# A change to a kernel

A Trainium2 kernel in raw Bass. Each change is traced through the code before it is run; then its result is given, and at the end why.

## The inputs

From the reference program:

~~~python
D_MODEL = 1024
BATCH = 1
SEQ = 1024
DEPTH = 1
N_MEM = 256
D_FF = 2816
D_POOL = 512
POOL_WINDOWS = (2, 4, 8, 16)
N_POOL_GROUPS = len(POOL_WINDOWS)
POOL_GROUP = D_POOL // N_POOL_GROUPS
D_SSM = 256
SSM_GROUP = 16
N_SSM_GROUPS = D_SSM // SSM_GROUP
SSM_STATE = 64
N_XHEADS = 4
XHEAD_DIM = D_MODEL // N_XHEADS
D_IN = D_POOL + D_SSM + 2 * D_MODEL
EPS = 1e-6
kernel_name = "hybrid_pool_s5_gated_encoder_layer"
~~~

The reference program's inputs, by name, type and shape:

~~~text
x: float32 [1, 1024, 1024]
mem: float32 [1, 256, 1024]
ffn1_norm: float32 [1, 1024]
ffn1_w_gate: float32 [1, 1024, 2816]
ffn1_w_up: float32 [1, 1024, 2816]
ffn1_w_down: float32 [1, 2816, 1024]
mix_norm: float32 [1, 1024]
w_in: float32 [1, 1024, 2816]
pool_w: float32 [1, 4, 128, 128]
pool_scale: float32 [1, 512]
w_pool_proj: float32 [1, 512, 1024]
ssm_a_re: float32 [1, 2, 16, 64]
ssm_a_im: float32 [1, 2, 16, 64]
ssm_log_dt: float32 [1, 2, 16]
ssm_b_re: float32 [1, 2, 16, 64, 16]
ssm_b_im: float32 [1, 2, 16, 64, 16]
ssm_c_re: float32 [1, 2, 16, 16, 64]
ssm_c_im: float32 [1, 2, 16, 16, 64]
ssm_d: float32 [1, 256]
w_glu_val: float32 [1, 256, 1024]
w_glu_gate: float32 [1, 256, 1024]
w_mix_out: float32 [1, 1024, 1024]
xattn_norm: float32 [1, 1024]
mem_norm: float32 [1, 1024]
w_q: float32 [1, 1024, 1024]
w_kv: float32 [1, 1024, 2048]
w_xo: float32 [1, 1024, 1024]
ffn2_norm: float32 [1, 1024]
ffn2_w_gate: float32 [1, 1024, 2816]
ffn2_w_up: float32 [1, 1024, 2816]
ffn2_w_down: float32 [1, 2816, 1024]
final_norm: float32 [1024]
~~~

## The kernel

This version passes the check below. Parts that the changes do not touch are left out, as marked.

~~~python
import numpy as np
import concourse.bass as bass
from concourse import mybir
from contextlib import ExitStack
F32 = mybir.dt.float32
F32R = mybir.dt.float32r
ALU = mybir.AluOpType
ACT = mybir.ActivationFunctionType
AX = mybir.AxisListType.X
P = 128
D = 1024
L = 1024
KT = D // P
HALF = 512
F_FF = 2816
FT = F_FF // P
# ... lines 17 to 23 left out
S = 64
# ... lines 25 to 32 left out
KP, FP, MP = KT // 2, FT // 2, KT // 2
# ... lines 34 to 53 left out
DN = (((0,), 0, (((0, 1), 1), ((1, 1), 1)), 2),
# ... lines 55 to 59 left out
      ((1, 3, -1), 2, (((0, 0), 1),), 6))
ACT_CHUNKS = ((0, 2), (2, 4), (4, 6), (6, 8), (8, 10))
DN_TARGETS = [sum(len(x[2]) for x in DN[:k]) for k in range(len(DN) + 1)]
DN_N = len(DN) * FP
DN_STEPS, DN_BANKS, DN_EVACS = len(DN) * (FP - 1), len(DN) * MP, DN_TARGETS[-1] * MP
LAST_STEPS, LAST_SUMS, LAST_SPREAD, LAST_ROOT = 4, 2, 2, 73
LAST_ODD, LAST_ODD_ADDS = (58, 59, 60, 62), (63, 64, 66)
LAST_EVEN, LAST_EVEN_ADDS = (67, 68), (71, 72)
SECOND_BY = ("dve",) * 6 + ("pool",) * 2
DVE_SECOND, POOL_SECOND = ([m for m in range(KT) if SECOND_BY[m] == by] for by in ("dve", "pool"))
TURNED_FIRST, EVEN_FIRST = (1, 3, 5, 7), (0, 2, 4, 6)
ODD_FIRST = (1, 3, 5, 7, 0, 2, 4, 6)
SUMS_AT, SPREAD_AT = (1, 2), (2, 0)
def bank_ring(f):
    uses = []
    for n in range(FT):
        for i in range(7):
            if f == 0:
                uses += [("turn", TURN_AT.index((n, i)))] if (n, i) in TURN_AT else []
                uses += [("kern", KERN_AT.index((n, i)))] if (n, i) in KERN_AT else []
# ... lines 80 to 82 left out
    uses += [("dn", s, mp) for s in range(len(DN)) for mp in range(MP)]
    return uses
RING_USES = [bank_ring(f) for f in range(2)]
BANK_AT = [{use: k for k, use in enumerate(uses)} for uses in RING_USES]
class Tally:
    def __init__(self, sem):
        self.sem, self.n = sem, 0
    def add(self, k=1):
        self.n += k
        return self.n
    def at(self, back=0):
        return self.n - back
class Pass:
    def __init__(self, kind, key, halves, raw):
        self.kind, self.key, self.halves, self.raw = kind, key, halves, raw
        self.landed, self.load_after, self.after, self.part = [], 0, [], 0
# ... lines 99 to 110 left out
def weight_plan():
# ... lines 112 to 114 left out
    at = units = unit_hi = high = sums = 0
    def take(kind, key, count, raw, low_by="pool"):
# ... lines 117 to 120 left out
        op.after = [holder[h].release for h in op.halves if holder[h]]
# ... lines 122 to 128 left out
        after = sorted({x for r in raw for x in last_read[r] if x})
        for r in raw:
            landed[r] += 16 * loads
        return after, [(r, landed[r]) for r in raw]
# ... lines 133 to 142 left out
    def ffn(f):
# ... lines 144 to 159 left out
        for s, (w, *_) in enumerate(DN):
            for kp in range(FP):
                r = (first + (kp // 2 if s == 0 else (FP + 1) // 2 + (s - 1) * FP + kp)) % 4
                part = kp % 2 if s == 0 else 0
# ... lines 164 to 183 left out
def build(nc, a):
    ctx = ExitStack()
    with ctx:
        def sem(name):
            return ctx.enter_context(nc.semaphore(name))
# ... lines 189 to 203 left out
        stat, norm, mem_rows = tensors(ctx, [("stat", [P, 2, 4, 4], F32), ("norm", [P, 4, L // P], F32),
# ... lines 205 to 263 left out
        d_act = scratch("d_act", (len(DN), FP, P, HALF))
        s_w_used, s_gstep, s_dstep, s_dbank = (sem(n) for n in ("w_used", "gu_op_done", "dn_step_done", "dn_bank_done"))
        released = {"used": s_w_used, "gstep": s_gstep, "dstep": s_dstep, "dbank": s_dbank}
# ... lines 267 to 281 left out
        s_msq, s_total, s_fac, s_fsp, s_mg, s_mn, s_xn = (sem(n) for n in
# ... lines 283 to 288 left out
            ("f_written", "kernels_done", "kernels_copied", "kernels_final"))
        s_rot, s_trig = sem("rotation_ready"), sem("rotation_functions_done")
        s_hspill, s_hload, s_pw, s_sst, s_uld = (sem(n) for n in
            ("h_spilled", "h_reloaded", "pool_w_loaded", "s_stored", "u_loaded"))
        s_step = [sem("ssm_step_loaded0"), sem("ssm_step_loaded1")]
        s_yst, s_yld = [sem("y_stored0"), sem("y_stored1")], sem("y_loaded")
        s_k_in, s_v_in = [sem("k_loaded0"), sem("k_loaded1")], [sem("v_loaded0"), sem("v_loaded1")]
# ... lines 296 to 301 stand in the diff
        s_prob, s_mixed = sem("probabilities_normalised"), sem("mixed_hi_written")
        s_tile, s_xf, s_xd, s_xt_hi, s_xt_lo, s_xb_hi, s_xb_lo, s_sq, s_sqadd = (sem(n) for n in
            ("x_tile_final", "x_scaled", "x_blocks_summed", "t_hi_written", "t_lo_written", "b_hi_written",
             "b_lo_written", "squared", "squares_added"))
        s_diag, s_spread, s_rn = sem("diag_written"), sem("norm_spread"), sem("norm_kept")
        s_gcopy, s_gadd, s_gate, s_silu, s_act, s_actst, s_act_g, s_gstore = (sem(n) for n in
            ("gu_bank_copied", "gu_bank_added", "gate_scaled", "silu_written", "act_written", "act_stored",
             "act_in_gate_written", "act_in_gate_stored"))
        s_acts = [[sem(f"acts_loaded{b}_{c}") for c in range(len(ACT_CHUNKS))] for b in range(4)]
        s_xre, s_a_hi, s_a_lo, s_dev = (sem(n) for n in ("x_reloaded", "act_hi_written", "act_lo_written", "dn_bank_added"))
        s_bgo, s_bhi, s_bsq, s_badd = (sem(n) for n in ("h_tiles_final", "next_hi_written", "h_squared", "h_squares_added"))
# ... lines 313 to 330 left out
        def raw_part(op, k):
            return raw_half(op.raw[0])[:, (op.part + k) * HALF:(op.part + k + 1) * HALF]
# ... lines 333 to 337 left out
        def act_home(s, kp):
            if kp == FP - 1:
                if DN[s][3] == 6:
                    return prep[:, 2 * KP * HALF:3 * KP * HALF].rearrange("p (k x) -> p k x", k=KP), 2
                t, c = ((acc[:], 0), (f_g[:, 0], 0), (acc[:], 1), (f_g[:, 0], 1), (sq[:], 0), (sq[:], 1))[DN[s][3]]
                return t.rearrange("p (c x) -> p c x", c=2), c
            where = (((xb_hi, 0), (xb_lo, 0), (xb_hi, 1)), ((xb_lo, 1), (xb_hi, 2), (xb_lo, 2)),
                     ((xt_lo, 0), (xt_lo, 1), (xt_lo, 2)), ((xt_hi, 0), (xt_hi, 1), (xt_hi, 2)))[DN[s][1]][kp // 4]
# ... lines 346 to 358 left out
        def ffn_bank(f, *use):
            r = BANK_AT[f][use] % 8
            pair = (finished["pairs", f] + 2 * f + r // 2) % 4
            return ps[pair if f else FIRST_PAIRS[pair]][:, r % 2]
# ... lines 363 to 365 left out
        dn_evacs = lambda f, s: DN_EVACS * f + MP * DN_TARGETS[s + 1]
# ... lines 367 to 415 left out
        def last_squares(q, c):
            a, b = slice(0, HALF), slice(HALF, L)
            return (f_g[:, 0, a], f_g[:, 0, b], rn[:, b], (rn[:, a], sq[:, b])[1 - c])[q]
# ... lines 419 to 425 left out
        def turned_bank(t):
            return ffn_bank(1, "dn", len(DN) - 1, t)
# ... lines 428 to 432 left out
        def _(pe):
# ... lines 434 to 449 left out
            def wait_low(op):
                by, count = op.low
                pe.wait_ge(s_w_low[by], count)
# ... lines 453 to 457 left out
            def take_pair():
                k = prod.n + taken[0]
                if k >= 4:
                    pe.wait_ge(s_free, prod.at(4 - 1 - taken[0]))
# ... lines 462 to 471 left out
            HALVES = [(lambda t, c=c: t[:, c, :], lambda x, c=c: x[:, c * HALF:(c + 1) * HALF]) for c in range(2)]
            def product(whi, wlo, xhi, xlo, tiles, t0=0, each=None, order=None):
                pair = take_pair()
                order = order or range(tiles)
                for k in order:
                    if each:
                        each()
                    three(pair, whi[:, t0 + k], wlo[:, t0 + k], xhi[:, k], xlo[:, k], k == order[0], k == order[-1],
                          HALVES, done=(k == order[-1]))
# ... lines 481 to 506 left out
            def ffn(f):
                finished["pairs", f] = prod.n
                def wait_bank(*use):
                    k = BANK_AT[f][use]
                    if k < 8:
# ... lines 512 to 515 left out
                        else:
                            pe.wait_ge(s_free, prod.at(2) if k < 4 else prod.n)
                        return
                    before = RING_USES[f][k - 8]
                    if before[0] == "dn":
                        s, mp = before[1:]
                        pe.wait_ge(s_dev, dn_evacs(f, s - 1) + (mp + 1) * len(DN[s][2]))
# ... lines 523 to 583 left out
                for n in range(1, FT):
                    for i, name in enumerate(GU_ORDER):
# ... lines 586 to 597 left out
                        if f == 1 and (n, i) == SPREAD_AT:
                            pe.wait_ge(s_diag, 1)
                            pe.wait_ge(s_xdiag, 2)
                            for c in range(2):
                                at = slice(c * HALF, (c + 1) * HALF)
# ... lines 603 to 608 left out
                        for kp in range(KP):
                            gu_pass(op, ffn_bank(f, "gu", n, i), kp)
                def dn_pass(op, d, mp):
                    s, kp = d // FP, d % FP
                    bank = ffn_bank(f, "dn", s, mp)
# ... lines 614 to 616 left out
                    mm(bank, w_hi[:, h, mp], ahi, kp == 0, False)
                    mm(bank, w_hi[:, h, mp], alo, False, False)
                    mm(bank, w_lo[:, h, mp], ahi, False, end,
                       signal=s_dbank if end else s_dstep if mp == MP - 1 else None)
                apart = DN_N - LAST_STEPS if f else DN_N
                for d in range(apart):
# ... lines 623 to 625 left out
                    for mp in range(MP):
                        if d % FP == 0:
                            wait_bank("dn", d // FP, mp)
                        dn_pass(op, d, mp)
                if f:
                    ops = [next(passes) for _ in range(LAST_STEPS)]
                    for mp in range(MP):
                        if mp == LAST_SPREAD:
                            last_spread(1)
                        for op, d in zip(ops, range(apart, DN_N)):
                            if mp == 0 and d == apart + LAST_SUMS:
                                last_sums(1)
                            if mp == 0:
                                wait_low(op)
                                pe.wait_ge(s_a_lo, DN_N * f + d + 1)
                            dn_pass(op, d, mp)
            def last_sums(c):
                if c == 0:
                    pe.wait_ge(s_scaled, len(TURNED_FIRST))
                    turn_out(0)
                pe.wait_ge(s_dev, dn_evacs(1, 5))
                pe.wait_ge(s_total, 4 - c)
                for t in range(HALF // P):
                    ins = nc.tensor.matmul(last_bank(c, 0)[:, t:t + 1], acc[:, c * HALF + t * P:c * HALF + (t + 1) * P],
# ... lines 650 to 658 stand in the diff
            def turn_out(t):
                pe.wait_ge(s_dev, dn_evacs(1, 5) + t + 1)
                for j in range(MP):
                    ins = nc.tensor.transpose(turned_bank(t)[:, j * P:(j + 1) * P], h[:, 2 * j + 1, t * P:(t + 1) * P], ident[:])
                ins.then_inc(s_oturn, 1)
            def last_spread(c):
# ... lines 665 to 667 left out
                pe.wait_ge(s_fac, 4 - c)
                if c == 0:
                    for t in range(HALF // P):
                        ins = nc.tensor.matmul(last_bank(0, 1)[:, t * P:(t + 1) * P], norm[:, 2, t:t + 1].to_broadcast([P, P]),
# ... lines 672 to 676 left out
            def wait_banks(f, s):
                pe.wait_ge(s_dev, dn_evacs(f, s))
            def turn_quarter(k, wait_bank):
                wait_bank("turn", k)
                pe.wait_ge(s_ee, k // 4 + 1)
                for j in range(4):
                    ins = nc.tensor.transpose(ffn_bank(0, "turn", k)[:, j * P:(j + 1) * P],
                                              ee_quarter(k)[:, j].rearrange("p e x -> p (e x)"), ident[:])
                ins.then_inc(s_turned, 1)
            def half_kernels(k, wait_bank):
# ... lines 687 to 689 left out
                for q in range(2):
                    for j in range(4):
                        c = 4 * half + j
                        ins = nc.tensor.matmul(ffn_bank(0, "kern", k)[2 * HG * j:2 * HG * (j + 1), 0:P],
# ... lines 694 to 714 left out
            for k in range(KT):
                w = kv_weights(k)
                pe.wait_ge(s_mg, k + 1)
                for t in range(2):
                    for c in range(2):
                        ins = nc.tensor.matmul(ps[t][:, c], mem_g[:, k, t * P:(t + 1) * P],
                                               w[:, c * HALF:(c + 1) * HALF], start=k == 0, stop=k == KT - 1)
                        if k == 6 and t == 0 and c == 0:
                            pe.wait_ge(s_fac, 2)
# ... lines 724 to 735 left out
                if k == 2:
                    pe.wait_ge(s_fac, 1)
                    first_spread(sums[:, 0, 0:N_MEM], slice(0, N_MEM)).then_inc(s_fsp, 1)
# ... lines 739 to 752 left out
            def pool_mix(g):
                pair = take_pair()
                wait_dve()
                three(pair, pw_hi[:, g], pw_lo[:, g], pooled[:, g % 2, 0], pooled[:, g % 2, 1], True, True,
                      HALVES, done=True)
                finished["pool mix", g] = prod.n
            def ssm_states(q):
# ... lines 760 to 764 left out
                for ri in range(2):
                    for dr in range(2):
                        for gg in range(2):
                            rhs = u_t[:, 2 * q + gg, :] if dr == 0 else u_t[:, 2 * q + gg, ::-1]
                            mm(pair[gg * S:(gg + 1) * S, ri, dr * NC:(dr + 1) * NC], e_m[:, dr, ri, gg * S:(gg + 1) * S],
                               rhs, True, True, done=(ri == 1 and dr == 1 and gg == 1))
            def ssm_out(q):
# ... lines 772 to 776 left out
                for dr in range(2):
                    for ri in range(2):
                        for gg in range(2):
                            rows = slice(gg * S, (gg + 1) * S)
                            x = sx[rows, ri, dr, 0:NC] if dr == 0 else sx[rows, ri, dr, 0:NC][:, ::-1]
                            mm(pair[:, gg, 0:NC], f_m[rows, ri, dr, :], x, False, dr == 1 and ri == 1,
                               done=(dr == 1 and ri == 1 and gg == 1))
# ... lines 784 to 914 left out
        def _(sp):
            def act_store(f, p):
                two = lambda t: t.rearrange("p (c x) -> p c x", c=2)
                sp.wait_ge(s_act_g, (FP - 1) * f + p + 1)
                sp.dma_start(d_act[1:4:2, p].rearrange("c p x -> p c x"), two(even_home(p)[:, 0])).then_inc(s_gstore, 16)
                sp.dma_start(d_act[6, p], even_home(p)[:, 1, 0:HALF]).then_inc(s_gstore, 16)
                sp.wait_ge(s_act, FP * f + p + 1)
                for x, to in ((two(acc[:]), d_act[0:3:2, p]), (two(sq[:]), d_act[4:6, p])):
                    sp.dma_start(to.rearrange("c p x -> p c x"), x).then_inc(s_actst, 16)
            def act_load(f, s, c):
# ... lines 925 to 927 left out
                sp.dma_start(t[:, k:k + k1 - k0], d_act[DN[s][3], k0:k1].rearrange("k p x -> p k x")).then_inc(arrived, 16)
            def before_down(f, d):
                if d == 0:
                    act_store(f, FP - 2)
                for s, first, emptied in ((2, 6, None), (3, 16, None), (4, 26, 0), (5, 40, 2), (6, 51, 3)):
                    if d == first and emptied is None:
                        sp.wait_ge(s_gstep, GU_N * (f + 1))
                    elif d == first:
                        sp.wait_ge(s_a_lo, DN_N * f + FP * (emptied + 1))
                    if first <= d < first + 2 * len(ACT_CHUNKS) and (d - first) % 2 == 0:
                        act_load(f, s, (d - first) // 2)
            def room(op):
                for by, count in op.load_after:
                    sp.wait_ge(s_w_low[by], count)
            def load_kv(u):
                b = KV_BUFFER[u]
                before = [p for p in range(u) if KV_BUFFER[p] == b]
                if before:
                    sp.wait_ge(s_kvused, before[-1] + 1)
                elif b == 4:
                    sp.wait_ge(s_fsp, 2)
                sp.dma_start(kv_home(u), a["kv"][u]).then_inc(s_kvraw[b], 16)
            def load_x(m):
                sp.dma_start(h[:, m], a["x"][m]).then_inc(s_x[m], 16)
            def store_values():
                sp.wait_ge(s_vlo, 2)
                for d, t in ((d_kv_hi, xt_hi), (d_kv_lo, xt_lo)):
                    sp.dma_start(d[1].rearrange("p (j c) -> p j c", j=4), t[:, :, KP - 2].bitcast(F32)).then_inc(s_vstore, 16)
            def store_keys(j):
                sp.wait_ge(s_klo, j + 1)
# ... lines 958 to 960 left out
            sp.dma_start(gains[:], a["gains"]).then_inc(s_gains, 16)
            sp.dma_start(mem_t[:], a["mem"]).then_inc(s_mem, 16)
            load_kv(0)
            load_x(0)
            sp.dma_start(start_room[:, 0:n_prep], a["prep"]).then_inc(s_pl, 16)
# ... lines 966 to 972 left out
            for op in plan:
                if op.kind == "unit":
                    room(op)
                    sp.dma_start(raw_half(op.raw[0]), a["weights"][op.key]).then_inc(raw_landed[op.raw[0]], 16)
                elif op.kind == "gu":
# ... lines 978 to 980 left out
                    if n == 1:
                        if f == 0:
# ... lines 983 to 989 left out
                            sp.wait_ge(s_kvused, 2 * KT - 2)
                        else:
                            sp.wait_ge(s_prod, finished["w_xo"])
# ... lines 993 to 996 left out
                    if f == 0 and n == FT - 1:
                        sp.wait_ge(s_tabst, 64)
                        sp.wait_ge(s_fstore, 32)
                        sp.wait_ge(s_kstore, 32)
                        for m in range(KT):
                            sp.dma_start(h[:, m], a["x"][m]).then_inc(s_xre, 16)
                    room(op)
                    for q, r in enumerate(op.raw):
                        sp.dma_start(raw_half(r), a[f"gu{f + 1}"][n, :, 2 * q:2 * q + 2, :].rearrange("p b x -> p (b x)")
                                     ).then_inc(raw_landed[r], 16)
                else:
                    f, s, kp = op.key
                    before_down(f, s * FP + kp)
                    room(op)
                    for k, b in enumerate(DN[s][0][:2]):
                        sp.dma_start(raw_part(op, k), a[f"dn{f + 1}"][b, kp]).then_inc(raw_landed[op.landed[0][0]], 16)
            for m, by in enumerate(SECOND_BY):
                if by == "dve":
                    sp.wait_ge(s_final, DVE_SECOND.index(m) + 1)
                else:
                    sp.wait_ge(s_pfinal, POOL_SECOND.index(m) + 1)
# ... lines 1018 to 1023 stand in the diff
                sp.dma_start(a["out"][m, :, 0:HALF], h[:, m, 0:HALF]).then_inc(s_out, 16)
            sp.wait_ge(s_out, 16 * 2 * KT)
        @block.gpsimd
        def _(pool):
            add = nc.gpsimd.tensor_tensor
            def landed(op, k=None):
                for r, count in op.landed if k is None else op.landed[k:k + 1]:
                    pool.wait_ge(raw_landed[r], count)
            def low(op, src):
                h = op.halves[0]
                hi, lo = (w[:, h].rearrange("p k c -> p (k c)") for w in (w_hi, w_lo))
                pool.wait_ge(s_w_high, op.high)
                add(lo, src, hi.bitcast(F32), op=ALU.subtract).then_inc(s_w_low["pool"], 1)
            def unit(op):
# ... lines 1038 to 1043 left out
                for name, count in op.after:
                    pool.wait_ge(released[name], count)
# ... lines 1046 to 1049 left out
                nc.gpsimd.tensor_scalar(hi, src, 1.0, 0.0, ALU.mult, ALU.add).then_inc(s_w_hi, 1)
# ... lines 1051 to 1117 left out
            def link(ins, tally=small):
                tally.add()
                ins.then_inc(tally.sem, 1)
                pool.wait_ge(tally.sem, tally.at())
# ... lines 1122 to 1183 left out
            for q in range(MP - 1):
                pool.wait_ge(s_bsq, KT + 2 * MP + q + 1)
                if q:
                    pool.wait_ge(s_fadd, q)
                add(acc[:, 0:HALF], acc[:, 0:HALF], last_squares(q, 0), op=ALU.add).then_inc(s_fadd if q < MP - 2 else s_total, 1)
            pool.wait_ge(s_scaled, len(TURNED_FIRST) + len(POOL_SECOND))
            pool.wait_ge(s_rows, 1)
            for m in POOL_SECOND:
                add(h[:, m, HALF:L], h[:, m, HALF:L], pool_factors(), op=ALU.mult).then_inc(s_pfinal, 1)
        @block.scalar
        def _(act):
# ... lines 1195 to 1215 left out
            def square_x(m):
                act.wait_ge(s_x[m], 16)
                nc.scalar.activation(x_sq[:, m], h[:, m], ACT.Square).then_inc(s_sq, 1)
            k_c, k_s, _ = kept(start_room[:, KEPT_AT:KEPT_AT + L])
            act.wait_ge(s_mem, 16)
            nc.scalar.activation(mem_sq[:], mem_t[:], ACT.Square).then_inc(s_msq, 1)
# ... lines 1222 to 1232 left out
            nc.scalar.activation(PL["c"], PL["rr"], ACT.Sin, scale=0.5).then_inc(s_pa, 1)
            nc.scalar.activation(k_s, k_ang, ACT.Sin)
            nc.scalar.activation(k_c, k_ang, ACT.Sin, scale=0.5).then_inc(s_pa, 1)
            def factor_high():
                root()
                wait_dve()
                nc.scalar.activation(norm_hi[:], norm[:, 2], ACT.Copy).then_inc(s_nhi, 1)
# ... lines 1240 to 1243 left out
            def block_high(op):
                if op.sum:
                    act.wait_ge(s_w_sum, op.sum)
                else:
                    for r, count in op.landed:
                        act.wait_ge(raw_landed[r], count)
                for name, count in op.after:
                    act.wait_ge(released[name], count)
                src = raw_block(op, block_of(op)) if op.kind == "gu" else raw_part(op, 0)
                nc.scalar.activation(w_hi[:, op.halves[0]].rearrange("p k c -> p (k c)"), src, ACT.Copy).then_inc(s_w_high, 1)
            def ffn(f, gi, weights_at, beside=lambda n, i: None, next_hi=None):
# ... lines 1255 to 1258 left out
                def square(m, dst):
                    nc.scalar.activation(dst[:], h[:, m], ACT.Square).then_inc(s_sq, 1)
# ... lines 1261 to 1263 left out
                def opening_raw():
                    for k in range(KP):
                        for j in range(2):
# ... lines 1267 to 1270 left out
                            nc.scalar.activation(X[j][:], h[:, m], ACT.Copy, scale=gain(m)).then_inc(s_xf, 1)
                            splits(("tile", m))
                        for j in range(2):
                            act.wait_ge(s_xd, 4 * (KP * f + k) + 2 * j + 2)
                            nc.scalar.activation(xt_hi[:, 2 * j:2 * j + 2, k], two(X[j]), ACT.Copy).then_inc(s_xt_hi, 1)
# ... lines 1276 to 1292 left out
                def block(k, b):
                    m, at = 2 * k + (b > 0), slice(HALF, L) if b == 2 else slice(0, HALF)
                    nc.scalar.activation(xb_hi[:, b, k], h[:, m, at], ACT.Copy, scale=gain(m)).then_inc(s_xb_hi, 1)
                def keys_high(j):
                    act.wait_ge(s_kvused, KT + 2 * j + 2)
                    nc.scalar.activation(k_out(j)[0], key_bank(j), ACT.Copy).then_inc(s_khi, 1)
                def values_high(t):
                    act.wait_ge(s_kvused, KT)
                    act.wait_ge(s_total, 2)
                    nc.scalar.activation(v_out(t)[0], ps[t][:], ACT.Copy, scale=mem_rows[:, t:t + 1]).then_inc(s_vhi, 1)
                def b_high(k):
                    act.wait_ge(s_xn, 2 * k + 2)
                    nc.scalar.activation(xb_hi[:, 0, k], h[:, 2 * k, 0:HALF], ACT.Copy).then_inc(s_xb_hi, 1)
                    nc.scalar.activation(xb_hi[:, 1:3, k], two(h[:, 2 * k + 1]), ACT.Copy).then_inc(s_xb_hi, 1)
                def t_high(k):
                    for j in range(2):
                        act.wait_ge(s_xd, 4 * k + 2 * j + 2)
                        nc.scalar.activation(xt_hi[:, 2 * j:2 * j + 2, k], two(h[:, 2 * k + j]), ACT.Copy).then_inc(s_xt_hi, 1)
                def opening_normalised():
                    act.wait_ge(s_fsp, 2)
                    act.wait_ge(s_pd, 3)
                    nc.scalar.activation(rn[:, 0:N_KEPT], start_room[:, KEPT_AT:KEPT_AT + N_KEPT], ACT.Copy).then_inc(s_kept, 1)
# ... lines 1315 to 1338 left out
                def copy(dst, n, i):
                    act.wait_ge(s_gstep, GU_N * f + 7 * n + i + 1)
                    nc.scalar.activation(dst, ffn_bank(f, "gu", n, i), ACT.Copy).then_inc(s_gcopy, 1)
                def silu(p, t):
                    even = even_home(p)
                    if f == 0:
                        act.wait_ge(s_gadd, gadds(f, 2 * p))
                        nc.scalar.activation(even[:, t], even[:, t], ACT.Silu, scale=-1.0 if t else 1.0).then_inc(s_silu, 1)
# ... lines 1347 to 1350 left out
                for n in range(FT):
                    F = gate_up_home(n)
                    for i in range(7):
# ... lines 1354 to 1369 left out
                        if f == 1 and n == 1 and i == 6:
                            act.wait_ge(s_spread, 1)
                            for c in range(2):
                                ins = nc.scalar.activation(rn[:, c * HALF:(c + 1) * HALF], ffn_bank(f, "spread", c), ACT.Copy)
# ... lines 1374 to 1396 left out
                if f == 0:
                    for q in range(MP):
                        act.wait_ge(s_bgo, MP + q + 1)
                        nc.scalar.activation(next_hi[:, 2 * q], h[:, 2 * q], ACT.Copy, scale=gains[:, gi + 1, 2 * q:2 * q + 1]
                                             ).then_inc(s_bhi, 1)
                    for q in range(MP):
                        square_next(f, MP + q, 2 * q)
                else:
                    for m in TURNED_FIRST:
                        apply_gain(m, 0)
                    for q in range(MP):
                        if q == 1:
                            act.wait_ge(s_fsp, 3)
                            nc.scalar.activation(pool_factors(), last_bank(1, 1), ACT.Copy).then_inc(s_rows, 1)
# ... lines 1411 to 1423 stand in the diff
                nc.scalar.activation(h[:, m, at], h[:, m, at], ACT.Copy, scale=gains[:, 5, m:m + 1]).then_inc(s_scaled, 1)
            def first_acts(f, i):
                last = GU_N * f + 7 * (FT - 1)
                for at, s, c in ((1, 0, 0), (1, 0, 1), (1, 0, 2), (1, 0, 3), (2, 0, 4), (2, 1, 0), (2, 1, 1),
                                 (7, 1, 2), (7, 1, 3), (7, 1, 4)):
                    if at == i:
# ... lines 1430 to 1433 left out
                        load(t[:, k:k + k1 - k0], d_act[DN[s][3], k0:k1].rearrange("k p x -> p k x"), acts_arrived(f, s, k0)[0])
            def last_square(q, c):
                at = slice(c * HALF, (c + 1) * HALF)
                nc.scalar.activation(last_squares(q, c), h[:, 2 * q, at], ACT.Square).then_inc(s_bsq, 1)
            def finish_half(d):
                if d in LAST_ODD:
                    q = LAST_ODD.index(d)
                    act.wait_ge(s_bgo, KT + q + 1)
# ... lines 1442 to 1445 left out
                    nc.scalar.activation((acc[:], rn[:], f_g[:, 0], rn[:])[q], h[:, 2 * q + 1], ACT.Square).then_inc(s_bsq, 1)
                if d in LAST_EVEN:
                    for q in (0, 1) if d == LAST_EVEN[0] else (2, 3):
                        act.wait_ge(s_bgo, KT + MP + q + 1)
                        if q == 0:
                            act.wait_ge(s_badd, KT - 2 + 3)
                        last_square(q, 1)
                if d == LAST_ROOT:
                    root(HALF // P)
            def act_high(f, d):
# ... lines 1456 to 1460 left out
                else:
                    name, count = dn_op(f, d - 4).release
                    act.wait_ge(released[name], count)
                nc.scalar.activation(xt_hi[:, 3, d % 4], src, ACT.Copy).then_inc(s_a_hi, 1)
            def square_next(f, q, m):
                if q > 2:
                    act.wait_ge(s_badd, (KT - 2) * f + q - 2)
                nc.scalar.activation((acc if q == 0 else (rn, sq)[q % 2])[:], h[:, m], ACT.Square).then_inc(s_bsq, 1)
            def finish_odd(d, f, next_hi, gi):
                first = FP * 5 + 5
                if first <= d < first + 2 * MP and (d - first) % 2 == 0:
                    m = d - first + 1
                    act.wait_ge(s_bgo, KT * f + m // 2 + 1)
                    if next_hi is not None:
                        nc.scalar.activation(next_hi[:, m], h[:, m], ACT.Copy, scale=gains[:, gi, m:m + 1]).then_inc(s_bhi, 1)
# ... lines 1476 to 1480 left out
            def beside_gate_up(n, i):
# ... lines 1482 to 1493 left out
                if (n, i) in ((7, 5), (17, 5)):
                    act.wait_ge(s_rot, 1 if n == 7 else 3)
                    nc.scalar.activation(t_s, t_c, ACT.Sin)
                    nc.scalar.activation(t_c, t_c, ACT.Sin, scale=0.5).then_inc(s_trig, 1)
# ... lines 1498 to 1600 left out
            for m in range(4, KT):
                wait_dve()
                high(m)
                if m == 4:
                    op = beside_splits
                    for r, count in op.landed:
                        act.wait_ge(raw_landed[r], count)
                    for name, count in op.after:
                        act.wait_ge(released[name], count)
# ... lines 1610 to 1668 left out
        def _(dve):
# ... lines 1670 to 1673 left out
            def link(ins, tally=step):
                tally.add()
                ins.then_inc(tally.sem, 1)
                dve.wait_ge(tally.sem, tally.at())
# ... lines 1678 to 1713 left out
            def factor_columns(n, signal=None, tally=step):
# ... lines 1715 to 1719 left out
                if signal:
                    v.scalar_tensor_tensor(out=y, in0=z, scalar=1.5, in1=y, op0=ALU.add, op1=ALU.mult).then_inc(signal, 1)
# ... lines 1722 to 1724 left out
            def factor_low(k, signal):
# ... lines 1726 to 1729 left out
                v.tensor_tensor(diag_lo[:].rearrange("p (c t) -> p c t", c=n), ident[:].unsqueeze(1).to_broadcast([P, n, P]),
                                z.unsqueeze(2).to_broadcast([P, n, P]), ALU.mult).then_inc(signal, 1)
# ... lines 1732 to 1760 left out
            for k in range(KT):
                v.tensor_scalar(mem_g[:, k], mem_t[:, k], gains[:, 3, k:k + 1], None, ALU.mult).then_inc(s_mg, 1)
# ... lines 1763 to 1827 left out
            def kernels_out(dr):
                for part in range(2):
                    dve.wait_ge(s_kern, 2 * dr + part + 1)
# ... lines 1831 to 1918 left out
            def ffn(f, gi, new=None, behind=lambda n: None, next_lo=None):
# ... lines 1920 to 1931 left out
                def x_sums(k, x, y):
# ... lines 1933 to 1936 left out
                    count = 4 * (KP * f + k)
                    dve.wait_ge(s_xd, count + 1)
                    v.tensor_tensor(x[:, C1], y[:, C1], x[:, C1], ALU.subtract).then_inc(s_xd, 1)
                    dve.wait_ge(s_xd, count + 2)
                    v.scalar_tensor_tensor(out=y[:, C1], in0=x[:, C0], scalar=-1.0, in1=y[:, C1],
                                           op0=ALU.mult, op1=ALU.subtract).then_inc(s_xd, 1)
                    dve.wait_ge(s_xd, count + 3)
                    v.scalar_tensor_tensor(out=y[:, C0], in0=y[:, C1], scalar=-1.0, in1=y[:, C0],
                                           op0=ALU.mult, op1=ALU.subtract).then_inc(s_xd, 1)
# ... lines 1946 to 1955 left out
                def x_low(k, b):
                    m, at = 2 * k + (b > 0), C1 if b == 2 else C0
                    dve.wait_ge(s_xb_hi, 2 * KP * f + (2 * KP + k if b == 2 else 2 * k + b) + 1)
                    v.scalar_tensor_tensor(out=xb_lo[:, b, k], in0=h[:, m, at], scalar=gains[:, gi, m:m + 1],
                                           in1=xb_hi[:, b, k].bitcast(F32), op0=ALU.mult, op1=ALU.subtract).then_inc(s_xb_lo, 1)
# ... lines 1961 to 1973 left out
                def values_low(t):
                    dve.wait_ge(s_vhi, t + 1)
                    hi, lo = v_out(t)
                    v.scalar_tensor_tensor(out=lo, in0=ps[t][:], scalar=mem_rows[:, t:t + 1], in1=hi.bitcast(F32),
                                           op0=ALU.mult, op1=ALU.subtract).then_inc(s_vlo, 1)
# ... lines 1979 to 1993 left out
                def opening_normalised():
# ... lines 1995 to 1997 left out
                    for m in range(KT):
                        v.scalar_tensor_tensor(out=h[:, m], in0=h[:, m], scalar=gains[:, gi, m:m + 1], in1=factor,
                                               op0=ALU.mult, op1=ALU.mult).then_inc(s_xn, 1)
# ... lines 2001 to 2051 left out
                def scale(n, t):
# ... lines 2053 to 2069 left out
                for n in range(f, FT):
# ... lines 2071 to 2077 left out
                    if f and n == 1:
# ... lines 2079 to 2082 left out
                        scale(0, 0)
# ... lines 2084 to 2095 left out
                    scale(n, 1)
# ... lines 2097 to 2101 left out
                    scale(n, 0)
# ... lines 2103 to 2110 left out
                for d in range(4, DN_N):
# ... lines 2112 to 2117 left out
                    if s and 3 <= k < 3 + MP and not (f == 1 and s == 6):
                        evacuate(f, s - 1, k - 3)
                        if s == 5:
                            dve.wait_ge(s_dev, dn_evacs(f, 3) + (k - 2) * len(DN[4][2]))
                            first(finals)
                    if f == 0:
                        finish_odd(d, f, next_lo, gi + 1)
                    else:
                        finish_half(d)
# ... lines 2127 to 2133 stand in the diff
                        next_low(f, MP + mp - 1, 2 * mp - 2, next_lo, gi + 1)
                    if f == 1 and mp == 1:
                        dve.wait_ge(s_rows, 1)
                        for m in DVE_SECOND[:3]:
                            scale_last(m, 1)
                    if f == 1 and mp == 2:
                        for m in DVE_SECOND[3:5]:
                            scale_last(m, 1)
                if f == 0:
                    next_low(f, KT - 1, KT - 2, next_lo, gi + 1)
                    for q in range(MP, KT):
                        add_next(f, q)
                else:
                    n = HALF // P
                    scale_last(DVE_SECOND[5], 1)
                    mean_square(last_bank(0, 0), n, step)
# ... lines 2150 to 2155 stand in the diff
                at = slice(c * HALF, (c + 1) * HALF)
                dve.wait_ge(s_bsq, KT + MP * (2 - c) + q + 1)
                tt(acc[:, at], acc[:, at], last_squares(q, c), ALU.add, tally=totals if q == MP - 2 + c else last_adds)
            def scale_last(m, c):
                at = slice(c * HALF, (c + 1) * HALF)
                if m == 0:
                    dve.wait_ge(s_fsp, 4 - c)
                v.scalar_tensor_tensor(out=h[:, m, at], in0=h[:, m, at], scalar=gains[:, 5, m:m + 1], in1=last_bank(c, 1),
                                       op0=ALU.mult, op1=ALU.mult).then_inc(s_final, 1)
            def finish_half(d):
                if d in LAST_ODD_ADDS:
                    q = LAST_ODD_ADDS.index(d) + 1
                    dve.wait_ge(s_bsq, KT + q + 1)
                    tt(acc[:], acc[:], (rn[:], f_g[:, 0], rn[:])[q - 1], ALU.add, tally=last_adds)
                if d in (69, 70):
                    for mp in (0, 1) if d == 69 else (2, 3):
                        evacuate(1, 5, mp)
                        dve.wait_ge(s_dev, dn_evacs(1, 4) + (mp + 1) * len(DN[5][2]))
# ... lines 2174 to 2177 left out
            def act_sum(k, p, last=False):
                x, y, even = acc, sq, even_home(p)
                C0, C1 = slice(0, HALF), slice(HALF, L)
# ... lines 2181 to 2184 left out
                if k == 2 and last:
                    tt(acts_at(len(DN) - 1, FP - 1), y[:, C0], y[:, C1], ALU.add)
# ... lines 2187 to 2201 left out
                    dve.wait_ge(s_w_high, op.high)
                    v.tensor_tensor(lo, raw_part(op, 0), hi.bitcast(F32), ALU.subtract).then_inc(s_w_low["dve"], 1)
            def evacuate(f, s, mp):
                dve.wait_ge(s_dbank, DN_BANKS * f + MP * s + mp + 1)
                dve.wait_ge(s_dev, dn_evacs(f, s - 1) + mp * len(DN[s][2]))
                bank = ffn_bank(f, "dn", s, mp)
# ... lines 2208 to 2213 stand in the diff
                    dve.wait_ge(s_w_low[by], count)
                dve.wait_ge(s_bhi, q + 1)
                stt(dst_lo[:, m], h[:, m], gains[:, gi, m:m + 1], ua_hi[:, m].bitcast(F32), ALU.mult, ALU.subtract, tally=to_pe)
            def add_next(f, q):
                dve.wait_ge(s_bsq, KT * f + q + 1)
                if q == KT - 1:
# ... lines 2220 to 2231 left out
            def s_out(t, pair, factor, tally):
# ... lines 2233 to 2235 left out
            def first_s(pair, factor, tally):
                dve.wait_ge(s_hspill, 16 * KT)
                s_out(0, pair, factor, tally)
            opening(mx_a[:, 0:L], first_s)
            s_out(1, wait_product(), rn[:], free)
# ... lines 2241 to 2326 left out
            def merged_low(m):
                wait_act()
                at = KT - 1 - m
# ... lines 2330 to 2432 left out
def pack(inputs):
# ... lines 2434 to 2454 left out
    for f in (1, 2):
        gu = np.stack([w[f"ffn{f}_w_gate"], w[f"ffn{f}_w_up"]]).reshape(2, KP, 2, P, FP, 2, P).transpose(4, 0, 5, 2, 3, 1, 6)
        arrays[f"gu{f}"] = gu.reshape(FT, 4, P, HALF).transpose(0, 2, 1, 3).copy()
        dn = w[f"ffn{f}_w_down"].reshape(FP, 2, P, MP, 2, P).transpose(4, 1, 0, 2, 3, 5)
        arrays[f"dn{f}"] = dn.reshape(4, FP, P, HALF).copy()
    return arrays
def kernel(**inputs):
# ... lines 2462 to 2488 left out
    for g, w in enumerate(WINDOWS):
        for side, t in enumerate((np.arange(PAD), np.arange(L - PAD, L))):
            count = np.minimum(t + w - w // 2, L) - np.maximum(t - w // 2, 0)
# ... lines 2492 to 2503 left out
~~~

## The check

Each version is built for the chip and then run in the instruction-level simulator with its race detector on. The run must end, and the outputs must be finite and agree with the reference within bounds. A version can fail by a data race, a semaphore race, a deadlock, NaN or inf, wrong values, a read of memory that it has not written, or a refusal by the build. The simulator fills memory that was never written with NaN and refuses most reads of bytes that still belong to an earlier tile.

## Change 1, to the kernel above

~~~diff
--- before.py
+++ after.py
@@ -296,6 +296,7 @@
         s_final, s_out = sem("out_half_final"), sem("out_stored")
         s_scaled, s_rows, s_pfinal = sem("gain_applied"), sem("factors_copied"), sem("out_half_final_by_pool")
         s_oturn, s_orows, s_fadd = sem("first_half_turned"), sem("out_rows_final"), sem("first_half_squares_added")
+        s_lhalf, s_orow0 = sem("last_bank_half_added"), sem("first_out_row_half_final")
         s_beside = sem("unit_hi_written_by_act")
         s_zeros = sem("zeros_written")
         s_xdiag, s_nhi = sem("x_diag_hi_written"), sem("norm_hi_written")
@@ -650,9 +651,10 @@
                                            ones[:, 0:1], start=True, stop=True)
                 ins.then_inc(s_norm, 1)
                 if c == 0:
-                    pe.wait_ge(s_bsq, KT + 3 * MP)
                     pe.wait_ge(s_fac, 3)
                     for t in range(HALF // P):
+                        if t % 2 == 0:
+                            pe.wait_ge(s_bsq, KT + 3 * MP + t // 2)
                         ins = nc.tensor.matmul(last_bank(1, 0)[:, t:t + 1], last_squares(MP - 1, c)[:, t * P:(t + 1) * P],
                                                ones[:, 0:1], start=True, stop=True)
                     ins.then_inc(s_norm, 1)
@@ -1018,6 +1020,8 @@
                 sp.dma_start(a["out"][m, :, HALF:L], h[:, m, HALF:L]).then_inc(s_out, 16)
             for t in range(HALF // P):
                 sp.wait_ge(s_orows, t + 1)
+                if t == 0:
+                    sp.wait_ge(s_orow0, 1)
                 sp.dma_start(a["out"][2 * t + 1, :, 0:HALF], h[:, 2 * t + 1, 0:HALF]).then_inc(s_out, 16)
             for k, m in enumerate(EVEN_FIRST):
                 sp.wait_ge(s_final, len(DVE_SECOND) + k + 1)
@@ -1411,13 +1415,19 @@
                         if q == 2:
                             for m in POOL_SECOND:
                                 apply_gain(m, 1)
-                        act.wait_ge(s_bgo, KT + 2 * MP + q + 1)
-                        last_square(q, 0)
+                        if q < MP - 1:
+                            act.wait_ge(s_bgo, KT + 2 * MP + q + 1)
+                            last_square(q, 0)
+                    for part, (s_ready, count) in enumerate(((s_lhalf, 1), (s_bgo, KT + 3 * MP))):
+                        act.wait_ge(s_ready, count)
+                        at = slice(part * HALF // 2, (part + 1) * HALF // 2)
+                        nc.scalar.activation(last_squares(MP - 1, 0)[:, at], h[:, KT - 2, at], ACT.Square).then_inc(s_bsq, 1)
                     root(HALF // P)
                     act.wait_ge(s_oturn, HALF // P)
                     act.wait_ge(s_fac, 4)
                     for t in range(HALF // P):
-                        nc.scalar.activation(h[:, 2 * t + 1, 0:HALF], turned_bank(t), ACT.Copy, scale=norm[:, 2, t:t + 1]
+                        at = slice(0, HALF if t else HALF // 2)
+                        nc.scalar.activation(h[:, 2 * t + 1, at], turned_bank(t)[:, at], ACT.Copy, scale=norm[:, 2, t:t + 1]
                                              ).then_inc(s_orows, 1)
             def apply_gain(m, c):
                 at = slice(c * HALF, (c + 1) * HALF)
@@ -2127,7 +2137,10 @@
                 if f == 1:
                     factor_diag(last_bank(1, 0), HALF, s_fac)
                 for mp in range(MP):
-                    evacuate(f, len(DN) - 1, mp)
+                    if f == 1 and mp == MP - 1:
+                        evacuate_last()
+                    else:
+                        evacuate(f, len(DN) - 1, mp)
                     dve.wait_ge(s_dev, dn_evacs(f, len(DN) - 2) + mp + 1)
                     first(finals)
                     if mp and next_lo is not None:
@@ -2150,6 +2163,10 @@
                     dve.wait_ge(s_norm, norms.add())
                     stt(norm[:, 0, 0:n], last_bank(1, 0)[:, 0:n], 1.0 / D, norm[:, 0, 0:n], ALU.mult, ALU.add, tally=to_act)
                     factor_columns(n, s_fac)
+                    dve.wait_ge(s_oturn, HALF // P)
+                    dve.wait_ge(s_fac, 4)
+                    v.tensor_scalar(h[:, 1, HALF // 2:HALF], turned_bank(0)[:, HALF // 2:HALF], norm[:, 2, 0:1], None, ALU.mult
+                                    ).then_inc(s_orow0, 1)
                     for m in EVEN_FIRST:
                         scale_last(m, 0)
             def add_last(q, c):
@@ -2208,6 +2225,15 @@
                 for (i, c), sign in DN[s][2]:
                     x = h[:, 2 * mp + i, c * HALF:(c + 1) * HALF]
                     v.scalar_tensor_tensor(out=x, in0=bank, scalar=0.5 * sign, in1=x, op0=ALU.mult, op1=ALU.add).then_inc(s_dev, 1)
+            def evacuate_last():
+                s, mp = len(DN) - 1, MP - 1
+                dve.wait_ge(s_dbank, DN_BANKS + MP * s + mp + 1)
+                dve.wait_ge(s_dev, dn_evacs(1, s - 1) + mp)
+                for part, done in enumerate((s_lhalf, s_dev)):
+                    at = slice(part * HALF // 2, (part + 1) * HALF // 2)
+                    x = h[:, 2 * mp, at]
+                    v.scalar_tensor_tensor(out=x, in0=ffn_bank(1, "dn", s, mp)[:, at], scalar=0.5 * DN[s][2][0][1], in1=x,
+                                           op0=ALU.mult, op1=ALU.add).then_inc(done, 1)
             def next_low(f, q, m, dst_lo, gi):
                 if m >= KT - 2:
                     by, count = dn_op(f, DN_N - 2 if m == KT - 1 else DN_N - 3).low
~~~

### Trace

1. The diff, hunk by hunk.
 - Semaphores: adds `s_lhalf` and `s_orow0`.
 - PE `last_sums(0)`: the `s_bsq` wait moves inside the column loop, giving counts KT+3·MP at t=0 and one more at t=2. It touches `last_bank(1, 0)` and `last_squares(3, 0)`.
 - SP: the store of the first odd row also waits for `s_orow0` at 1.
 - ACT: the square of `h[:, 6, 0:512]` is split in two, gated by `s_lhalf` and `s_bgo`. The first turned-row copy is cut to columns 0:256.
 - DVE loop: the last `evacuate` becomes `evacuate_last()`.
 - DVE after `factor_columns(n, s_fac)`: a new `tensor_scalar` takes columns 256:512 of `turned_bank(0)` into `h[:, 1, 256:512]`.
 - DVE `evacuate_last`: two half adds, signalling `s_lhalf` and then `s_dev`.

2. `s_bsq` counts. KT=8 and MP=4. Pass 0 gives 8, the odd squares bring 12, and the even squares of the second half bring 16. On ACT, q=0,1,2 bring 17, 18, 19, and the two parts bring 20 and 21. PE waits for 8+12+0=20 at t=0, and for 21 at t=2. Columns t=0,1 read squares 0:256 (part 0) and t=2,3 read 256:512 (part 1). The waits match the bytes. GpSimd waits for at most 8+8+3=19, so its counts are unmoved.

3. Does putting `pe.wait_ge(s_fac, 3)` ahead of the `s_bsq` waits make a cycle? Increment 3 comes from DVE's `factor_diag(last_bank(1, 0), HALF, s_fac)`, issued before the mp loop. It needs nothing from the split squares, so there is no cycle.

4. ACT operands. `last_squares(3, 0)` is `(rn[:, a], sq[:, b])[1]`, that is `sq[:, 512:1024]`, cut at 0:256 and 256:512. The source is `h[:, KT - 2]` = `h[:, 6]`. In `evacuate_last`, mp=3, so x is `h[:, 6, at]`, and `DN[6][2]` is `((0, 0), 1)`, so half 0 with sign +1. These are the bytes that the old `evacuate` wrote. Part 0 waits for `s_lhalf` ≥ 1, raised by the part 0 add. Part 1 waits for `s_bgo` ≥ 20, signalled through `first(finals)` after `s_dev` is complete. The halves are disjoint, so ACT squaring 0:256 while DVE writes 256:512 shares no byte.

5. `s_dev` total. The old call incremented once for its single target. The new one increments once, on part 1. `dve.wait_ge(s_dev, dn_evacs(f, len(DN) - 2) + mp + 1)` is still reachable.

6. Part 0 no longer raises `s_dev`, so could `turn_out(3)` overwrite the bank that part 0 reads? `turn_out(3)` waits for the full `s_dev`, which shows only part 1 done. The printed call in `last_sums(0)` is `turn_out(0)`, which uses the bank of mp=0. The calls for t=1..3 are in lines left out. If they follow `last_sums(0)` on PE, the wait for `s_bsq` 20 covers it: that increment follows ACT's wait for `s_lhalf`. This point stays open, on an unseen line.

7. Could `scale_last(6, 0)` on DVE read part 0 without a wait? DVE has by then waited for the second `s_norm`, which PE raises after `s_bsq` 21, and ACT reached that after `s_lhalf`. The chain closes it.

8. The new DVE `tensor_scalar`. Its scalar `norm[:, 2, 0:1]` is written by `factor_columns(n, s_fac)`, and `dve.wait_ge(s_fac, 4)` covers the read. Its output `h[:, 1, 256:512]` is read by the PE transposes (j=0, t=2,3), which are finished once `s_oturn` is 4. There is one PSUM input and an SBUF output, which is legal. SP waits for both halves before storing, so the SBUF side is ordered.

9. The PSUM side of that instruction. ACT runs `act.wait_ge(s_oturn, HALF // P)`, `act.wait_ge(s_fac, 4)`, then at t=0 reads `turned_bank(t)[:, at]` with columns 0:256. DVE runs `dve.wait_ge(s_oturn, HALF // P)`, `dve.wait_ge(s_fac, 4)`, then reads `turned_bank(0)[:, HALF // 2:HALF]`. `turned_bank(0)` is `ffn_bank(1, "dn", 6, 0)`: one [128, 512] fp32 span, 2 KiB, exactly one bank. Both reads cover all 128 partitions, hence all four quadrants.

10. Does anything order the two reads? ACT's read raises `s_orows`, which only SP is shown waiting for. DVE's read raises `s_orow0`, which only SP waits for. Neither engine waits for the other, and both are released by the same increments: the fourth `s_oturn` and the fourth `s_fac`. ACT's read of bank 0 is first in its loop, and DVE's is the next instruction after its waits, so the two coincide. No wait separates them.

11. Do disjoint columns or read-only access excuse it? The Trainium skill's PSUM page says they do not: any two engines on one bank × quadrant at once collide, ScalarE read with VectorE read included, even at disjoint columns. The code agrees: `last_bank(1, 1)` is read by ACT in the `pool_factors()` copy, which raises `s_rows`, and DVE runs `dve.wait_ge(s_rows, 1)` before `scale_last(m, 1)` reads that bank, although both only read it. The new pair lacks such a wait.

12. Weighing. Counts, shapes, SBUF ordering and progress all hold, apart from the unseen placement in step 6. The certain fault is the unordered ACT and DVE access to the bank of `turned_bank(0)`, present on every schedule. No wrong value or hang is seen ahead of it. The forecast is a race report for a PSUM bank conflict at the first turned row.

Verdict before the run: it fails with a data race (chance of passing: 10 in 100).

### Result

The version failed with a data race.

~~~text
PsumBankConflict: PSUM bank conflict (core 0): DVE READ(ps0) and the earlier Activation READ(ps0) both use PSUM bank 1, partitions 0-31, and nothing orders them: the earlier instruction is Activation instruction #1145 and engine DVE is only synchronized with Activation instructions through #1144.
Prior Instruction I-16002 : ACT Activation wait:S[norm_on_diagonals]>=4 out=[dt.float32@h_set+1024:[[8192, 128], [1, 256]]] in=[dt.float32@ps0_set+512:[[1024, 128], [1, 256]], 0, dt.float32@norm_set+16:[[32, 128], [1, 1]], 0] func=ActivationFunctionType.Copy  update:S[out_rows_final]++1
Current Instruction I-19637 : DVE TensorScalarPtr wait:S[norm_on_diagonals]>=4 out=[dt.float32@h_set+1280:[[8192, 128], [1, 256]]] in=[dt.float32@ps0_set+768:[[1024, 128], [1, 256]], dt.float32@norm_set+16:[[32, 128], [1, 1]]] op0=AluOpType.mult reverse0=False op1=AluOpType.bypass reverse1=False apply_transpose=False is_tensor_scalar_addr=False is_scalar_tensor_tensor=False is_tensor_tensor_scan=False negate_second_output=False  update:S[first_out_row_half_final]++1
~~~

## Trying a fix

Steps 9 to 11 found it. Activation #1145 is the first turned-row copy, columns 0:256 of `turned_bank(0)`; DVE I-19637 is the new `tensor_scalar` on 256:512. Both wait only for `norm_on_diagonals`>=4 and `s_oturn`, leaving DVE synchronized through #1144. DVE needs the copy's own `s_orows` increment.

~~~diff
--- before.py
+++ after.py
@@ -2166,4 +2166,5 @@
                     dve.wait_ge(s_oturn, HALF // P)
                     dve.wait_ge(s_fac, 4)
+                    dve.wait_ge(s_orows, 1)
                     v.tensor_scalar(h[:, 1, HALF // 2:HALF], turned_bank(0)[:, HALF // 2:HALF], norm[:, 2, 0:1], None, ALU.mult
                                     ).then_inc(s_orow0, 1)
~~~

The first `s_orows` increment is attached to the copy itself, so DVE reads the bank only after ACT has left it, and ACT's later copies use other turned banks. No count changes: the later increments follow the counted one on ACT. ACT's copy needs nothing from the new DVE instruction, so no cycle appears. The remaining risk is a later conflict hidden by this stop, among the last `scale_last` calls or the stores; their printed waits look complete. Chance of passing: 92 in 100.

The patched version passed the check.

The run confirms that one wait cures the fault: ACT's first copy completes before DVE reads the same bank, and no second fault showed in the simulator; the patched version was not run on a chip. The split of the row between ACT and DVE stays, but the overlap of its two halves is given up.

## Why change 1 failed

The deciding rule is on the Trainium skill's PSUM page: two engines may not use one bank × quadrant at once, reads against reads and disjoint columns included. Before the change, ACT alone copied the whole of each `turned_bank(t)` out, so no second reader had to be ordered.

A chip would be exposed too: the page measures ScalarE-read with VectorE-read raising `PSUM_COLLISION`, with colliding reads mostly returning wrong data. This kernel on a chip: not run.

The trace in hindsight. The forecast was right, and by the right cause. Step 10 decided it, after step 9 had placed both reads in one bank; step 11 supplied the rule. Step 6 rested on left-out `turn_out` calls. Step 6 is also wrong that the full `s_dev` shows only part 1 done: part 1 follows part 0 in DVE's in-order queue, so its completion covers part 0 as well. The message counts in the same way, with DVE synchronized "through #1144". The wait in `turn_out(3)` is therefore enough wherever that call stands. The patched version keeps `evacuate_last`, the split squares and the moved `s_fac` wait, so step 3's finding of no cycle held, and the doubt of step 6 ended without a report in the simulator.

To carry over. When part of a PSUM read moves to another engine, check that waits, direct or through another engine, order the two engines' accesses to that bank × quadrant, even if both only read and their columns are disjoint; shared start conditions do not order them.
